# MLP down projection: Strassen left-operand sums computed in the up phase and passed through DRAM, with the final row output regrouped on the Vector engine

A Trainium2 kernel in Tile, reviewed for correctness before it was run.

## The reference

~~~python
import math
import jax
import jax.numpy as jnp
from jax import lax
import numpy as np
D_MODEL = 1024
BATCH = 1
SEQ = 1024
DEPTH = 1
HYENA_WIDTH = D_MODEL // 2
ATTN_WIDTH = D_MODEL - HYENA_WIDTH
ATTN_HEAD_DIM = 64
ATTN_HEADS = ATTN_WIDTH // (2 * ATTN_HEAD_DIM)
IN_WIDTH = 3 * HYENA_WIDTH + 3 * ATTN_WIDTH
FILTER_EMB_DIM = 33
FILTER_ORDER = 64
FILTER_TARGET = 1e-2
FILTER_FAST_DECAY_PCT = 0.3
FILTER_SLOW_DECAY_PCT = 1.5
D_FF = 4 * D_MODEL
ROPE_THETA = 10000.0
Q_BLOCK = 128
NORM_EPS = 1e-6
SUBLN_EPS = 1e-5
kernel_name = 'hybrid_hyena_diffattn_encoder_block'
F32 = jnp.float32
def rms_norm(x, gain, eps=NORM_EPS):
    xf = x.astype(F32)
    y = xf * lax.rsqrt(jnp.mean(xf * xf, axis=-1, keepdims=True) + eps)
    return (y * gain.astype(F32)).astype(x.dtype)
def short_conv_centred(u, w, b):
    L = u.shape[1]
    up = jnp.pad(u, ((0, 0), (1, 1), (0, 0)))
    return up[:, 0:L] * w[0] + up[:, 1:L + 1] * w[1] + up[:, 2:L + 2] * w[2] + b
def hyena_positional_features(L):
    bands = (FILTER_EMB_DIM - 1) // 2
    t = jnp.linspace(0.0, 1.0, L, dtype=F32)[:, None]
    w = (2.0 * math.pi / L) * jnp.arange(L, dtype=F32)[:, None]
    f = jnp.linspace(1e-4, bands - 1, bands, dtype=F32)[None, :]
    fw = f * w
    return jnp.concatenate([t, jnp.cos(fw), -jnp.sin(fw)], axis=-1)
def hyena_decay_window(L):
    t = jnp.linspace(0.0, 1.0, L, dtype=F32)[:, None]
    max_decay = math.log(FILTER_TARGET) / FILTER_FAST_DECAY_PCT
    min_decay = math.log(FILTER_TARGET) / FILTER_SLOW_DECAY_PCT
    deltas = jnp.linspace(min_decay, max_decay, HYENA_WIDTH, dtype=F32)[None, :]
    return jnp.exp(-t * jnp.abs(deltas))
def implicit_filters(z, decay, w1, b1, w2, b2, w3, b3, w4, freq):
    freq = freq.astype(F32)
    h = jnp.sin(freq * (z @ w1.astype(F32) + b1.astype(F32)))
    h = jnp.sin(freq * (h @ w2.astype(F32) + b2.astype(F32)))
    h = jnp.sin(freq * (h @ w3.astype(F32) + b3.astype(F32)))
    h = (h @ w4.astype(F32)).reshape(z.shape[0], 2, HYENA_WIDTH)
    h = h * decay[:, None, :]
    return h[:, 0], h[:, 1]
def fft_conv(u, h):
    L = u.shape[1]
    n = 2 * L
    uf = jnp.fft.rfft(u, n=n, axis=1)
    hf = jnp.fft.rfft(h, n=n, axis=0)
    return jnp.fft.irfft(uf * hf[None], n=n, axis=1)[:, :L]
def bidirectional_long_conv(u, h_fwd, h_bwd, bias):
    u32 = u.astype(F32)
    y_fwd = fft_conv(u32, h_fwd)
    y_bwd = jnp.flip(fft_conv(jnp.flip(u32, axis=1), h_bwd), axis=1)
    return y_fwd + y_bwd + u32 * bias.astype(F32)
def hyena_mixer(u, conv_w, conv_b, h_fwd, h_bwd, filt_bias):
    u = short_conv_centred(u, conv_w, conv_b)
    x0, x1, v = jnp.split(u, 3, axis=-1)
    y = bidirectional_long_conv(v * x1, h_fwd, h_bwd, filt_bias)
    return (y * x0.astype(F32)).astype(u.dtype)
def rope_tables(L):
    inv = ROPE_THETA ** (-jnp.arange(0, ATTN_HEAD_DIM, 2, dtype=F32) / ATTN_HEAD_DIM)
    ang = jnp.arange(L, dtype=F32)[:, None] * inv[None, :]
    ang = jnp.concatenate([ang, ang], axis=-1)
    return jnp.cos(ang), jnp.sin(ang)
def apply_rope(x, cos, sin):
    x = x.astype(F32)
    x1, x2 = jnp.split(x, 2, axis=-1)
    rot = jnp.concatenate([-x2, x1], axis=-1)
    return x * cos[None, :, None, None, :] + rot * sin[None, :, None, None, :]
def differential_attention(q, k, v, lam):
    B, S = q.shape[0], q.shape[1]
    nb = S // Q_BLOCK
    qb = q.reshape(B, nb, Q_BLOCK, ATTN_HEADS, 2, ATTN_HEAD_DIM).transpose(1, 0, 3, 4, 2, 5)
    kt = k.transpose(0, 2, 3, 1, 4)
    vt = v.astype(F32).transpose(0, 2, 1, 3)
    def block(q_blk):
        s = jnp.einsum('bhcqd,bhcsd->bhcqs', q_blk, kt)
        p = jax.nn.softmax(s, axis=-1)
        w = p[:, :, 0] - lam * p[:, :, 1]
        return jnp.einsum('bhqs,bhse->bhqe', w, vt)
    o = lax.map(block, qb)
    return o.transpose(1, 0, 3, 2, 4).reshape(B, S, ATTN_HEADS, 2 * ATTN_HEAD_DIM)
def setup_inputs(seed: int = 0) -> dict:
    key = jax.random.key(seed)
    ks = jax.random.split(key, 32)
    def nrm(k, shape, std):
        return std * jax.random.normal(k, shape, F32)
    def gain(k, n):
        return 1.0 + nrm(k, (DEPTH, n), 0.01)
    return {
        'x': jax.random.normal(ks[0], (BATCH, SEQ, D_MODEL), F32),
        'attn_pre_gain': gain(ks[1], D_MODEL),
        'attn_post_gain': gain(ks[2], D_MODEL),
        'w_in': nrm(ks[3], (DEPTH, D_MODEL, IN_WIDTH), D_MODEL ** -0.5),
        'conv_w': nrm(ks[4], (DEPTH, 3, 3 * HYENA_WIDTH), 3 ** -0.5),
        'conv_b': nrm(ks[5], (DEPTH, 3 * HYENA_WIDTH), 0.02),
        'filt_w1': nrm(ks[6], (DEPTH, FILTER_EMB_DIM, FILTER_ORDER), FILTER_EMB_DIM ** -0.5),
        'filt_b1': nrm(ks[7], (DEPTH, FILTER_ORDER), 0.1),
        'filt_w2': nrm(ks[8], (DEPTH, FILTER_ORDER, FILTER_ORDER), FILTER_ORDER ** -0.5),
        'filt_b2': nrm(ks[9], (DEPTH, FILTER_ORDER), 0.1),
        'filt_w3': nrm(ks[10], (DEPTH, FILTER_ORDER, FILTER_ORDER), FILTER_ORDER ** -0.5),
        'filt_b3': nrm(ks[11], (DEPTH, FILTER_ORDER), 0.1),
        'filt_w4': nrm(ks[12], (DEPTH, FILTER_ORDER, 2 * HYENA_WIDTH), 0.02),
        'filt_freq': 1.0 + nrm(ks[13], (DEPTH, FILTER_ORDER), 0.01),
        'filt_bias': nrm(ks[14], (DEPTH, HYENA_WIDTH), 1.0),
        'lam_q1': nrm(ks[15], (DEPTH, ATTN_HEAD_DIM), 0.1),
        'lam_k1': nrm(ks[16], (DEPTH, ATTN_HEAD_DIM), 0.1),
        'lam_q2': nrm(ks[17], (DEPTH, ATTN_HEAD_DIM), 0.1),
        'lam_k2': nrm(ks[18], (DEPTH, ATTN_HEAD_DIM), 0.1),
        'subln_gain': gain(ks[19], 2 * ATTN_HEAD_DIM),
        'w_out': nrm(ks[20], (DEPTH, HYENA_WIDTH + ATTN_WIDTH, D_MODEL), (HYENA_WIDTH + ATTN_WIDTH) ** -0.5),
        'mlp_pre_gain': gain(ks[21], D_MODEL),
        'mlp_post_gain': gain(ks[22], D_MODEL),
        'w_up': nrm(ks[23], (DEPTH, D_MODEL, D_FF), D_MODEL ** -0.5),
        'w_down': nrm(ks[24], (DEPTH, D_FF, D_MODEL), D_FF ** -0.5),
    }
def reference(x, attn_pre_gain, attn_post_gain, w_in, conv_w, conv_b, filt_w1, filt_b1, filt_w2, filt_b2,
              filt_w3, filt_b3, filt_w4, filt_freq, filt_bias, lam_q1, lam_k1, lam_q2, lam_k2, subln_gain,
              w_out, mlp_pre_gain, mlp_post_gain, w_up, w_down):
    B, S, _ = x.shape
    z = hyena_positional_features(S)
    decay = hyena_decay_window(S)
    cos, sin = rope_tables(S)
    scale = ATTN_HEAD_DIM ** -0.5
    for l in range(DEPTH):
        h = rms_norm(x, attn_pre_gain[l])
        proj = h @ w_in[l]
        u_hy = proj[..., :3 * HYENA_WIDTH]
        q, k, v = jnp.split(proj[..., 3 * HYENA_WIDTH:], 3, axis=-1)
        h_fwd, h_bwd = implicit_filters(z, decay, filt_w1[l], filt_b1[l], filt_w2[l], filt_b2[l],
                                        filt_w3[l], filt_b3[l], filt_w4[l], filt_freq[l])
        y_hy = hyena_mixer(u_hy, conv_w[l], conv_b[l], h_fwd, h_bwd, filt_bias[l])
        q = apply_rope(q.reshape(B, S, ATTN_HEADS, 2, ATTN_HEAD_DIM), cos, sin) * scale
        k = apply_rope(k.reshape(B, S, ATTN_HEADS, 2, ATTN_HEAD_DIM), cos, sin)
        v = v.reshape(B, S, ATTN_HEADS, 2 * ATTN_HEAD_DIM)
        lam_init = 0.8 - 0.6 * math.exp(-0.3 * l)
        lam = (jnp.exp(jnp.sum(lam_q1[l].astype(F32) * lam_k1[l].astype(F32)))
               - jnp.exp(jnp.sum(lam_q2[l].astype(F32) * lam_k2[l].astype(F32))) + lam_init)
        o = differential_attention(q, k, v, lam)
        o = rms_norm(o, subln_gain[l], SUBLN_EPS) * (1.0 - lam_init)
        y_attn = o.reshape(B, S, ATTN_WIDTH).astype(x.dtype)
        mix = jnp.concatenate([y_hy, y_attn], axis=-1) @ w_out[l]
        x = x + rms_norm(mix, attn_post_gain[l])
        h = rms_norm(x, mlp_pre_gain[l])
        y = jnp.square(jax.nn.relu(h @ w_up[l])) @ w_down[l]
        x = x + rms_norm(y, mlp_post_gain[l])
    return x
_first_inputs = setup_inputs
def setup_inputs(seed=0):
    import zlib
    import numpy as np
    out = dict(_first_inputs(seed))
    spreads = {}
    factors = {'attn_pre_gain': 10.722,
     'attn_post_gain': 38.949,
     'filt_freq': 8.0,
     'lam_k1': 21.609,
     'lam_k2': 37.626,
     'subln_gain': 64.0,
     'mlp_pre_gain': 52.516,
     'mlp_post_gain': 61.947,
     'conv_b': 5.595,
     'lam_q1': 5.043,
     'lam_q2': 3.303}
    for name, (base, spread) in spreads.items():
        noise = np.random.default_rng([zlib.crc32(name.encode()), seed]).standard_normal(out[name].shape)
        drawn = base * np.exp(spread * noise) if base else spread * noise
        out[name] = jnp.asarray(drawn.astype(out[name].dtype))
    for name, factor in factors.items():
        out[name] = (out[name] * factor).astype(out[name].dtype)
    return out
_narrow_inputs = setup_inputs
def setup_inputs(seed=0):
    out = dict(_narrow_inputs(seed))
    wider = {'attn_post_gain': 5.67,
     'lam_k2': 12.0,
     'subln_gain': 12.0,
     'mlp_pre_gain': 6.35,
     'mlp_post_gain': 7.49}
    for name, times in wider.items():
        mean = out[name].mean()
        out[name] = (mean + times * (out[name] - mean)).astype(out[name].dtype)
    return out
_drawn_inputs = setup_inputs
def setup_inputs(seed=0):
    import zlib
    import numpy as np
    out = dict(_drawn_inputs(seed))
    spreads = {}
    factors = {'lam_k2': 8.0, 'subln_gain': 8.0, 'conv_b': 2.673}
    for name, (base, spread) in spreads.items():
        noise = np.random.default_rng([zlib.crc32(name.encode()), seed]).standard_normal(out[name].shape)
        drawn = base * np.exp(spread * noise) if base else spread * noise
        out[name] = jnp.asarray(drawn.astype(out[name].dtype))
    for name, factor in factors.items():
        out[name] = (out[name] * factor).astype(out[name].dtype)
    return out
~~~

## The kernel before

This version passed the check below.

Parts that the change does not touch are left out, as marked.

~~~python
import math
import concourse.bass as bass
import concourse.tile as tile
from concourse import mybir
from concourse.masks import make_identity
from concourse._compat import with_exitstack
F32 = mybir.dt.float32
F32R = mybir.dt.float32r
I32 = mybir.dt.int32
AF = mybir.ActivationFunctionType
ALU = mybir.AluOpType
AX = mybir.AxisListType
PSUM = bass.MemoryType.PSUM
P = 128
D = 1024
L = 1024
KT = D // P
HW = 512
NH = 4
DH = 64
NF = 32
EPS = 1e-6
SUB_EPS = 1e-5
ORDER = (4, 8, "mlp", 5, 9, "s0", 6, 10, "s1", 7, 11)
LAG = 2
LAG2 = 4
CONV_LAG = 8.0
EHS = "PV"
EWG = ("VPPVVVVVV", "PPVVVVVVV")
EWU = ("V" * 9, "V" * 9)
EUV = "VPVPVPVV"
ELV = "PP"
EIV = "PPP"
EYC = "AP"
EWO = "PP"
EWL = "AV"
WL = 5
PSTEP = (11, 12, 15, 16, 19, 20, 23, 24)
VSTEP = (0, 1, 2, 3, 4, 5, 6, 7)
WSTEP = (25, 26, 27, 28, 29, 31, 32, 33)
NB = (1, 3)
LAGW = 2
SPL = (2, 1)
LDI = 3
STK = 3
TAIL = ((0, 0, (0, 1)), (1, 0, (2, 3)), (2, 0, (4, 5)), (3, 0, (6,)), (4, 1, (0, 1, 2, 3)), (5, 0, (7,)), (5, 1, (4, 5, 6, 7)))
LASTCUT = ((0, 512), (512, 256), (768, 256))
ET = mybir.EngineType
MAN = {ET.PE, ET.DVE, ET.Activation}
HALF = math.sqrt(0.5)
LAM_INIT = 0.8 - 0.6 * math.exp(0.0)
MAGIC = 12582912.0
PI_LO = 3.1415925
# ... lines 54 to 57 left out
def encoder_block(ctx, tc, a, out):
# ... lines 59 to 61 left out
    V = nc.vector
    G = nc.gpsimd
    cp = ctx.enter_context(tc.tile_pool(name="cp", bufs=1))
    sm = ctx.enter_context(tc.tile_pool(name="sm", bufs=4))
    S = ctx.enter_context(tc.tile_pool(name="S", bufs=1))
    ps = ctx.enter_context(tc.tile_pool(name="ps", bufs=1, space=PSUM))
    turn = [0]
    NBUF = {"A": 32, "B": 12, "W": 6, "T": 8, "U": 6}
    def slot(tag, shape, dt, name):
        return S.tile(shape, dt, tag=tag, bufs=NBUF[tag], name=name)
    def bank(name, tag=None):
# ... lines 73 to 75 left out
        return ps.tile([P, 512], F32, tag=tag, bufs=2 if tag == "t" else 1, name=name)
    def bank2(name):
        return ps.tile([P, 1024], F32, tag="b2", bufs=2, name=name)
    def f32(t):
        return t.bitcast(F32)
    def rsqrt(v, n, name):
        r = sm.tile([P, n], F32, tag=f"rs_r{n}", bufs=2, name=name + "_r")
        h = sm.tile([P, n], F32, tag=f"rs_h{n}", bufs=2, name=name + "_h")
        t = sm.tile([P, n], F32, tag=f"rs_t{n}", bufs=2, name=name + "_t")
# ... lines 85 to 96 left out
    def mean_rstd(ssq, n, name):
        v = sm.tile([P, n], F32, tag="rs_v", name=name + "_v")
        r = sm.tile([P, n], F32, tag="rs_r", name=name + "_r")
        t = sm.tile([P, n], F32, tag="rs_t", name=name + "_t")
# ... lines 101 to 117 left out
    eps_t = cp.tile([P, 1], F32, name="eps_t")
    V.memset(eps_t, EPS)
    warm = cp.tile([P, 1], F32, name="warm")
    act(out=warm, in_=eps_t, func=AF.Sqrt)
    ident = cp.tile([P, P], F32, name="ident")
    make_identity(nc, ident)
    ones = cp.tile([P, 1], F32, name="ones")
# ... lines 125 to 145 left out
    cols = cp.tile([P, 64], F32, name="cols")
    sub8 = cp.tile([P, 1], F32, name="sub8")
    gcols = cp.tile([P, 8], F32, name="gcols")
    def load_cols(t, to):
        n = t.shape[0]
        colp = bank("colp")
# ... lines 152 to 207 left out
    ssq = cp.tile([P, 8], F32, name="ssq")
# ... lines 209 to 286 left out
    SLOT = [((0, 2, 1, 3)[j % 4], j // 4) for j in range(8)]
# ... lines 288 to 290 left out
    RE, IM = slice(0, 256), slice(256, 512)
    ADD, SUB, MUL = ALU.add, ALU.subtract, ALU.mult
# ... lines 293 to 364 left out
    def filter_mlp():
# ... lines 366 to 391 left out
        wsd = slot("B", [P, 2, HW], F32, "wsd")
        V.tensor_tensor(out=wsd[:, 0, :], in0=w4[:, 0, :], in1=w4[:, 1, :], op=ALU.add)
        V.tensor_tensor(out=wsd[:, 1, :], in0=w4[:, 0, :], in1=w4[:, 1, :], op=ALU.subtract)
        ws = [cp.tile([P, 2, HW], F32R, tag=f"gb{s + 1}", name=f"ws{s}") for s in range(2)]
        rounded("A", ws[0], wsd)
        less("P", ws[1], wsd, ws[0])
        hs = [sm.tile([P, 512], F32R, tag="gr", bufs=2, name=f"h3{g}") for g in range(2)]
# ... lines 399 to 405 left out
    def filter_spectrum(hf):
        dec = []
        for i in range(2):
            t = slot("T", [P, 4, 256], F32, f"dec{hf}_{i}")
            nc.sync.dma_start(out=t, in_=a["c_decay"][4 * i:4 * i + 4, :, hf * 256:hf * 256 + 256].rearrange("t p c -> p t c"))
            dec.append(t)
        fb = slot("T", [1, 256], F32, f"fb{hf}")
        nc.sync.dma_start(out=fb, in_=a["filt_bias"][:, hf * 256:hf * 256 + 256])
        hsd = [[slot("B", [P, 2, 2, 256], F32R, f"hsd{hf}_{j}_{s}") for s in range(2)] for j in range(4)]
        for i in range(8):
# ... lines 416 to 424 left out
            if i == 0:
                V.tensor_tensor(out=t[0:1, 0, :], in0=t[0:1, 0, :], in1=fb, op=ALU.add)
            j, rt = SLOT[i]
            act(out=hsd[j][0][:, rt], in_=t, func=AF.Copy)
# ... lines 429 to 443 left out
    def conv_unit(hf, uv):
        c0, nm = hf * 256, f"u{hf}"
        bk, cp_ = {}, {}
        def fetch(j, copy=None):
# ... lines 448 to 450 left out
            if copy:
                cp_[j] = sm.tile([P, 512], F32, tag="gr", bufs=2, name=f"{copy}{j}{nm}")
# ... lines 453 to 460 left out
        def filters(kt):
            out = []
            for m in range(2):
                g = slot("T", [P, 2, 2, 256], F32, f"G{m}{nm}{kt}")
                nc.sync.dma_start(out=g.rearrange("p s c n -> p s (c n)"), in_=g_dram[hf][2 * kt + m])
                out.append(g)
            return out
        fetch(4, "ce")
# ... lines 469 to 486 left out
        for t, n, w, op in ((ex, 0, 0, ADD), (ex, 1, 0, SUB), (ey, 0, 1, SUB), (ey, 1, 1, ADD)):
            tt("V", t[:, n, :], ev0[:, w, :], ev1[:, w, :], op)
            yield T512
        gs = filters(0)
        oc = yield from sum_diff_(1, "o" + nm)
        od = yield from sum_diff_(3, "o" + nm)
# ... lines 493 to 505 left out
        for o_, i_, c_, op in ((nx, RE, 0, SUB), (nx, IM, 1, ADD), (ex, RE, 0, ADD), (ex, IM, 1, SUB)):
            tt("V", o_[:, 1, i_], ex[:, 1, i_], cr0[c_], op)
            yield T256
        yield from unit_product(0, hf, (nx, ex), gs)
        gs = filters(1)
        oo = pairs(f"oo{nm}")
        V.scalar_tensor_tensor(out=oo[:, 0, RE], in0=cr1[0], scalar=-1.0, in1=a1[:, RE], op0=MUL, op1=SUB)
        yield T256
        tt("V", oo[:, 0, IM], cr1[1], a1[:, IM], SUB)
# ... lines 515 to 520 left out
        for o_, sgs in ((ny, (-HALF, HALF)), (ey, (HALF, -HALF))):
            for n, sg in enumerate(sgs):
                V.scalar_tensor_tensor(out=o_[:, n, :], in0=oo[:, n, :], scalar=sg, in1=ey[:, n, :], op0=MUL, op1=ADD)
                yield T512
        yield from unit_product(1, hf, (ny, ey), gs)
    def unit_product(kt, hf, X, gs):
        u = 2 * kt + hf
        nm = f"u{hf}{kt}"
        for m in range(2):
            g = gs[m]
            x = X[m].rearrange("p s (c n) -> p s c n", c=2)
            t2 = slot("T", [P, 2, 2, 256], F32, f"t2{m}{nm}")
# ... lines 533 to 539 left out
            yield T512
            V.tensor_tensor(out=x[:, :, 1, :], in0=x[:, :, 1, :], in1=t2[:, :, 1, :], op=ALU.add)
            yield T512
        ab = slot("T", [P, 2, 512], F32, f"ab{nm}")
        df = slot("T", [P, 2, 512], F32, f"df{nm}")
        y0, y1, y2, y3 = (X[m][:, s] for m, s in ((0, 0), (1, 0), (1, 1), (0, 1)))
        V.tensor_tensor(out=ab[:, 0, :], in0=y0, in1=y1, op=ALU.add)
        yield T512
        V.tensor_tensor(out=ab[:, 1, :], in0=y2, in1=y3, op=ALU.add)
        yield T512
        V.tensor_tensor(out=df[:, 0, :], in0=y0, in1=y1, op=ALU.subtract)
# ... lines 551 to 556 left out
        for m, t in ((0, ab), (1, df)):
            V.tensor_tensor(out=pq[m][:, 0, :], in0=t[:, 0, :], in1=t[:, 1, :], op=ALU.add)
            yield T512
            V.tensor_tensor(out=pq[m][:, 1, :], in0=t[:, 0, :], in1=t[:, 1, :], op=ALU.subtract)
# ... lines 561 to 564 left out
    for step in ORDER:
        if step == "mlp":
            hs3, ws4 = filter_mlp()
        elif step in ("s0", "s1"):
            if not fwd:
                load_fwd()
            filter_spectrum(int(step[1]))
        else:
            convs[step] = short_conv(step, "U", f"sc{step}")
            if step >= 8:
                x1c = convs[step - 4]
                V.tensor_tensor(out=x1c, in0=x1c, in1=convs[step], op=ALU.mult)
                uvT.append(x1c)
    uv = [[slot("B", [P, 2, HW], F32R, f"uv{j}_{s}") for s in range(2)] for j in range(4)]
    def turn_uv():
        order = (4, 0, 6, 2, 5, 1, 7, 3)
        tps = {}
        def turn(j):
            tp = tps[j] = bank(f"uvt{j}")
            for c in range(4):
                nc.tensor.transpose(out=tp[:, c * P:(c + 1) * P], in_=uvT[c][:, j * P:(j + 1) * P], identity=ident)
            act(out=uv[SLOT[j][0]][0][:, SLOT[j][1], :], in_=tp, func=AF.Copy)
        turn(order[0])
        for n, j in enumerate(order):
# ... lines 589 to 592 left out
            yield T512
    qk_dram = [tc.dram_tile([NH, 2, 2, DH, L], F32, name=f"qk{t}") for t in range(2)]
    rope = [cp.tile([P, L], F32, tag=f"gb{i + 1}", name=f"rope{i}") for i in range(2)]
    for i in range(2):
        nc.sync.dma_start(out=rope[i], in_=a["c_rope"][i])
    def turned_by(t, out, pt, table):
        if t == 0:
            V.scalar_tensor_tensor(out=out, in0=pt, scalar=DH ** -0.5, in1=table, op0=MUL, op1=MUL)
        else:
            V.tensor_tensor(out=out, in0=pt, in1=table, op=MUL)
    x0_dram = [tc.dram_tile([P, L], F32, name=f"x0d{c}") for c in range(4)]
    dft_done = [-1]
    clock = {"PE": 0.0, "DVE": CONV_LAG}
    beside = []
    def step_pe(us):
        clock["PE"] += us
        while beside and clock["DVE"] < clock["PE"]:
            try:
                clock["DVE"] += next(beside[0])
# ... lines 612 to 673 left out
    def v_weights(pr):
        ws = []
        for kh in range(2):
            nm = f"wv{pr}{kh}"
            raw = slot("B", [P, 4, 256], F32, nm + "_raw")
            nc.sync.dma_start(out=raw, in_=a["w_in"][0].rearrange("(k p) n -> p k n", p=P)[:, 4 * kh:4 * kh + 4, 2560 + pr * 256:2816 + pr * 256])
            ws.append(col_split_as(raw, nm, "B", [P, 4, 256], ELV[pr]))
        return ws
    def v_tile(pr, ws, i, pt, col):
# ... lines 683 to 689 left out
    def v_out(pr, i, n, pt):
        if (pr, i // 4) not in vv:
            vv[pr, i // 4] = slot("B", [P, 4, 256], F32, f"v{pr}{i // 4}")
        act(out=vv[pr, i // 4][:, i % 4:i % 4 + n, :].rearrange("p i e -> p (i e)"), in_=pt[:, 0:256 * n], func=AF.Copy)
    wv = [v_weights(0)]
    for i in range(0, 8, 2):
# ... lines 696 to 698 left out
        v_out(0, i, 2, pt)
    wv.append(v_weights(1))
    ycat = [[[None, None] for _ in range(2)] for _ in range(8)]
    def ycat_tile(c):
# ... lines 703 to 722 left out
    def inverse_split(j, hf):
        ra, rb = pqs[j, hf, "raw"]
        q = pqs[j, hf, 0]
        if j == 0:
            tt(EIV[0], q, ra, rb, ADD)
            yield
            tt(EIV[1], ra, ra, rb, SUB)
        elif j == 2:
            tt(EIV[0], q[:, RE], ra[:, RE], rb[:, IM], SUB)
            tt(EIV[0], q[:, IM], ra[:, IM], rb[:, RE], ADD)
# ... lines 733 to 735 left out
        else:
            sm_, df_ = (IM, RE) if j == 1 else (RE, IM)
            sd = sm.tile([P, 512], F32, tag="gr", bufs=2, name=f"sd{j}{hf}")
# ... lines 739 to 741 left out
            if j == 1:
                V.scalar_tensor_tensor(out=q, in0=sd, scalar=HALF, in1=ra, op0=MUL, op1=ADD)
                yield
                V.scalar_tensor_tensor(out=ra, in0=sd, scalar=-HALF, in1=ra, op0=MUL, op1=ADD)
            else:
                for z, sg in ((RE, -HALF), (IM, HALF)):
                    V.scalar_tensor_tensor(out=q[:, z], in0=sd[:, z], scalar=sg, in1=ra[:, z], op0=MUL, op1=ADD)
                    V.scalar_tensor_tensor(out=ra[:, z], in0=sd[:, z], scalar=-sg, in1=ra[:, z], op0=MUL, op1=ADD)
                    yield
    def inverse(j, hf):
# ... lines 752 to 773 left out
    lsum = cp.tile([P, 2], F32, name="lsum")
    lprod = slot("B", [P, 2, DH], F32, "lprod")
    for n in range(2):
        V.tensor_tensor(out=lprod[:, n, :], in0=lamv[:, 2 * n, :], in1=lamv[:, 2 * n + 1, :], op=ALU.mult)
    V.tensor_reduce(out=lsum, in_=lprod, axis=AX.X, op=ALU.add)
    lexp = cp.tile([P, 2], F32, name="lexp")
    act(out=lexp, in_=lsum, func=AF.Exp)
    nlam = cp.tile([P, 1], F32, name="nlam")
# ... lines 782 to 796 left out
    def score(n):
        hd, qt = divmod(n, 8)
        nm = f"{hd}_{qt}"
        if qt == 0:
            soft[hd, "r0"] = sm.tile([P, 8], F32, tag="r0s", name=f"r0s{hd}")
        soft["m", n] = sm.tile([P, 2], F32, tag="nmax", name="nm" + nm)
        soft["r", n] = sm.tile([P, 2], F32, tag="r1", name="r1" + nm)
# ... lines 804 to 827 left out
    def mix(n):
        pp, r1 = [soft["p", n, e] for e in range(2)], soft["r", n]
        V.scalar_tensor_tensor(out=pp[0], in0=pp[1], scalar=r1[:, 1:2], in1=pp[0], op0=ALU.mult, op1=ALU.add)
    def weights_t(n):
        wt = soft["wt", n] = slot("T", [P, 2, 512], F32, f"wt{n}")
# ... lines 833 to 839 left out
    def values(n):
        h, i = divmod(n, 4)
        hd = h // 2
        if i == 0:
            soft["ov", h] = bank(f"o{h}", "o")
            if h % 2 == 0:
                soft["ss", hd] = sm.tile([P, 8], F32, tag="oss", name=f"oss{hd}")
# ... lines 847 to 859 left out
    def norm_scale(hd, hfs):
        n, c0 = 4 * len(hfs), 4 * hfs[0]
        v = sm.tile([P, n], F32, tag=f"rs_v{n}", bufs=2, name=f"vsl{hd}{c0}")
        r0s = soft[hd, "r0"][:, c0:c0 + n]
        V.scalar_tensor_tensor(out=v, in0=r0s, scalar=SUB_EPS, in1=r0s, op0=ALU.mult, op1=ALU.mult)
        yield
        V.scalar_tensor_tensor(out=v, in0=soft["ss", hd][:, c0:c0 + n], scalar=1.0 / P, in1=v, op0=ALU.mult, op1=ALU.add)
        yield
        r = yield from rsqrt(v, n, f"sl{hd}{c0}")
        for z, hf in enumerate(hfs):
            osb = soft["o", 2 * hd + hf]
# ... lines 871 to 876 left out
    def norm_t(h):
        tp = soft["ot", h] = bank(f"ot{h}", "x")
        for i in range(4):
            nc.tensor.transpose(out=tp[:, i * P:(i + 1) * P], in_=soft["o", h][:, 1, i * P:(i + 1) * P], identity=ident)
    def norm_hi(h):
        hd, hf = divmod(h, 2)
# ... lines 883 to 885 left out
    def norm_lo(h):
        yd = ycat[4 + h // 2][h % 2]
        V.scalar_tensor_tensor(out=yd[1], in0=soft["ot", h], scalar=sub8, in1=f32(yd[0]), op0=MUL, op1=SUB)
    wo = {}
    def out_weights(k, eng):
# ... lines 891 to 893 left out
        for h_ in range(2):
            sl = slice(h_ * 512, h_ * 512 + 512)
            raw = sm.tile([P, 512], F32, tag="gr", bufs=2, name=f"wo_raw{k}{h_}")
            nc.sync.dma_start(out=raw, in_=a["w_out"][0, k * P:(k + 1) * P, sl])
            rounded(eng[0], hi[:, sl], raw)
            less(eng[1], lo[:, sl], raw, hi[:, sl])
    pieces = [(j, hf) for j in range(4) for hf in range(2)]
    load_stacks(0)
    NQ = 8 * NH
    mixed = {}
    def out_product(i, cs):
        hf, q0 = i // 4, (i % 4) * P
        if i not in mixed:
            mixed[i] = bank2(f"mix{i}")
        for c in cs:
            for n, (s, o) in enumerate(((0, 0), (0, 1), (1, 0))):
                for mh in range(2):
                    sl = slice(mh * 512, mh * 512 + 512)
                    mm(out=mixed[i][:, sl], lhsT=ycat[c][hf][s][:, q0:q0 + P], rhs=wo[c][o][:, sl],
                       start=(c == 0 and n == 0), stop=(c == 7 and n == 2))
    plan = {}
    slow = {}
    def at(n, fn, *args):
        plan.setdefault(n, []).append((fn, args))
    def run(n, *fns):
        for fn, args in plan.get(n, ()):
# ... lines 920 to 1011 left out
    gb1 = cp.tile([P, D], F32, tag="gb1", name="gb1")
    nc.sync.dma_start(out=gb1, in_=a["attn_post_gain"].broadcast_to([P, D]))
    gb2 = cp.tile([P, D], F32, tag="gb2", name="gb2")
    nc.sync.dma_start(out=gb2, in_=a["mlp_pre_gain"].broadcast_to([P, D]))
    SINGLE = ("tt", "ox")
    x1_dram = [tc.dram_tile([P, D], F32, name=f"x1d{i}") for i in range(8)]
    h2T = [None] * 8
    res, junks, turned = {}, {}, {}
    def post_load(i):
        xt = slot("T", [P, D], F32, f"xr{i}")
        nc.sync.dma_start(out=xt, in_=xv[i])
        res[i] = (xt, slot("B", [P, D], F32, f"mt{i}"), sm.tile([P, 2], F32, tag="sq", name=f"sq{i}"))
    def post_square(i):
        xt, t, sq = res[i]
        junk = sm.tile([P, D], mybir.dt.bfloat16, tag="gr", bufs=2, name=f"ms{i}")
        junks[i] = junk
        act(out=junk, in_=mixed[i], func=AF.Square, accum_out=sq[:, 0:1])
        V.tensor_tensor(out=t, in0=mixed[i], in1=gb1, op=ALU.mult)
        r = mean_rstd(sq[:, 0:1], 1, f"pn{i}")
        V.scalar_tensor_tensor(out=xt, in0=t, scalar=r, in1=xt, op0=ALU.mult, op1=ALU.add)
        nc.sync.dma_start(out=x1_dram[i], in_=xt)
    def post_norm(i):
        xt, t, sq = res[i]
        act(out=junks[i], in_=xt, func=AF.Square, accum_out=sq[:, 1:2])
        V.tensor_tensor(out=t, in0=xt, in1=gb2, op=ALU.mult)
        r = mean_rstd(sq[:, 1:2], 1, f"n2{i}")
        V.tensor_scalar(out=t, in0=t, scalar1=r, scalar2=None, op0=ALU.mult)
    def norm2_t(i):
# ... lines 1040 to 1050 left out
    XB = {}
    XF = {}
# ... lines 1053 to 1057 left out
    def norm2_split(i):
# ... lines 1059 to 1071 left out
        b12 = sm.tile([P, 512], F32, tag="gr", bufs=2, name=f"b12{i}")
# ... lines 1073 to 1077 left out
        for k in range(4):
            V.tensor_tensor(out=XF["T3"][k][:, q], in0=turned[i][1][:, k * P:(k + 1) * P], in1=b12[:, k * P:(k + 1) * P], op=SUB)
        for k in range(4):
            V.tensor_tensor(out=XF["T1"][k][:, q], in0=XF["T1"][k][:, q], in1=f32(h2T[k][1][:, q]), op=SUB)
    def x_second():
        XF["T2"] = XF["T4"] = x_tiles2("T2f", "T", F32)
        for k in range(4):
            V.tensor_tensor(out=XF["T2"][k], in0=XF["B22"][k], in1=XF["T1"][k], op=SUB)
    def x_fourth():
        for s_, op in ((0, SUB), (1, ADD)):
            for k in range(4):
                x, y = f32(XB["B21"][s_][k]), XF["T2"][k]
                V.tensor_tensor(out=y, in0=(x, y)[s_], in1=(y, x)[s_], op=op)
    def x_split(nm):
        XB[nm] = [x_tiles(nm + "h"), x_tiles2(nm + "l", "B") if nm in ("T3", "T4") else x_tiles(nm + "l")]
        for k in range(4):
            act(out=XB[nm][0][k], in_=XF[nm][k], func=AF.Copy)
            less("V", XB[nm][1][k], XF[nm][k], XB[nm][0][k])
    NP = NF // 2
    EARLY = 6
    gd = [tc.dram_tile([P, L], F32, name=f"gu{f}") for f in range(NF)]
    XOF = {1: "B11", 2: "B21", 3: "B22", 4: "T4", 5: "T1", 6: "T2", 7: "T3"}
    WOF = {1: "A11", 2: "A12", 3: "S4", 4: "A22", 5: "S1", 6: "S2", 7: "S3"}
    WTAG = {"A11": "W", "A12": "W", "A22": "W", "S1": "B", "S2": "B", "S3": "B", "S4": "T"}
    wp, uraw, xb2, bx, gts, early = {}, {}, {}, {}, {}, {}
    def first_weights(p, tag, eng="P"):
        raw = col_raw(a["w_up"][0], 2 * p, f"wu{p}", tag)
        return raw
    def first_split(p, raw, tag, eng="P"):
        if tag == "A":
            for n, z in (("A11", 0), ("A12", 1)):
                hi, lo = (slot("A", [P, 4, P], F32R, f"wu{p}{n}{s_}") for s_ in range(2))
                act(out=hi, in_=raw[:, 4 * z:4 * z + 4, :], func=AF.Copy)
                less(eng, lo, raw[:, 4 * z:4 * z + 4, :], hi)
                wp[p, n] = hi, lo
            return
        hi, lo = col_split_as(raw, f"wu{p}", tag, [P, KT, P], eng)
        for n, z in (("A11", 0), ("A12", 1)):
            wp[p, n] = hi[:, 4 * z:4 * z + 4, :], lo[:, 4 * z:4 * z + 4, :]
    def up_raws(p):
        uraw[p] = []
        for z in range(2):
            raw = slot("U", [P, 4, 256], F32, f"wur{p}{z}")
            nc.sync.dma_start(out=raw, in_=a["w_up"][0].rearrange("(k p) n -> p k n", p=P)[:, 4 * z:4 * z + 4, p * 256:p * 256 + 256])
            uraw[p].append(raw)
    def block(p, n):
        return uraw[p][int(n[2]) - 1][:, :, (int(n[1]) - 1) * P:int(n[1]) * P]
    def piece(p, n):
        t = slot("W" if n == "S4" and p < 2 else WTAG[n], [P, 2, 4, P], F32R, f"w{n}_{p}")
        wp[p, n] = t[:, 0], t[:, 1]
        return t
# ... lines 1129 to 1133 left out
    OVER = {"S1": "A22", "S3": "A21", "S2": "A11", "S4": "A12"}
    def sums(p, eng="V"):
        e = G if eng == "P" else V
        a11, a12, a21, a22 = (block(p, n) for n in ("A11", "A12", "A21", "A22"))
        e.tensor_tensor(out=a22, in0=a21, in1=a22, op=ADD)
        e.tensor_tensor(out=a21, in0=a11, in1=a21, op=SUB)
        e.tensor_tensor(out=a11, in0=a22, in1=a11, op=SUB)
        e.tensor_tensor(out=a12, in0=a12, in1=a11, op=SUB)
    def split(p, n, eng="V"):
        piece(p, n)
# ... lines 1144 to 1146 left out
    def product(p, m, out):
        w, x = wp[p, WOF[m]], XB[XOF[m]]
        for k in range(4):
            for n, (s_, o) in enumerate(((0, 0), (0, 1), (1, 0))):
                mm(out=out, lhsT=w[s_][:, k, :], rhs=x[o][k],
                   start=(m in (1, 2, 5) and k == 0 and n == 0), stop=(k == 3 and n == 2), skip_group_check=m in (3, 4, 6, 7))
    def squared(c):
        V.scalar_tensor_tensor(out=c, in0=c, scalar=0.0, in1=c, op0=ALU.max, op1=ALU.mult)
    def store(f, t, h=None):
        sl = slice(0, L) if h is None else slice(512 * h, 512 * h + 512)
        nc.gpsimd.dma_start(out=gd[f][:, sl], in_=t)
    def xbank(p):
        if p in (4, 5):
            if p not in xb2:
                xb2[p] = bank(f"ux{p}", "t")
            return xb2[p]
        q, half = (p % 2, p // 2) if p < 4 else (p, 0)
        if q not in xb2:
            xb2[q] = bank2(f"ux{q}")
        return xb2[q][:, 512 * half:512 * half + 512]
    def early_sum(p):
        if p >= 4:
            if p not in early:
                early[p] = sm.tile([P, 512], F32, tag="gr", bufs=2, name=f"gc{p}")
            return early[p]
        if p // 2 not in early:
            early[p // 2] = cp.tile([P, 2, 512], F32, tag=f"gb{p // 2 + 1}", name=f"gc{p // 2}")
        return early[p // 2][:, p % 2, :]
    def rows1(p):
        if p not in gts:
            gts[p] = [slot("U", [P, 2, 512], F32, f"ga{p}"), None]
        return gts[p][0]
    def rows2(p):
        if gts[p][1] is None:
            gts[p][1] = cp.tile([P, 2, 512], F32, tag=f"gb{p % 2 + 1}", name=f"gb_{p}")
        return gts[p][1]
    def m1(p):
        product(p, 1, xbank(p))
        c = early_sum(p) if p < EARLY else rows1(p)[:, 0, :]
        act(out=c, in_=xbank(p), func=AF.Copy)
    def m2(p):
        y = bank(f"uy{p}", "ox"[p % 2] if p < EARLY else "t")
        product(p, 2, y)
        c = early_sum(p) if p < EARLY else rows1(p)[:, 0, :]
        V.tensor_tensor(out=c, in0=y, in1=c, op=ADD)
        squared(c)
        if p < EARLY:
            store(2 * p, c, 0)
    def m6(p):
        product(p, 6, xbank(p))
        act(out=rows1(p)[:, 1, :], in_=xbank(p), func=AF.Copy)
    def m5(p):
        bx[p] = bank(f"uz{p}", "ox"[p % 2])
        product(p, 5, bx[p])
    def m7(p):
        product(p, 7, xbank(p))
        c = rows2(p)[:, 1, :]
        act(out=c, in_=xbank(p), func=AF.Copy)
        V.tensor_tensor(out=c, in0=bx[p], in1=c, op=ADD)
        squared(c)
    def m4(p):
        product(p, 4, xbank(p))
        c = rows2(p)[:, 0, :]
        act(out=c, in_=xbank(p), func=AF.Relu)
        V.tensor_tensor(out=c, in0=xbank(p), in1=c, op=MUL)
        store(2 * p + 1, rows2(p).rearrange("p h n -> p (h n)"))
    def m3(p):
        product(p, 3, bx[p])
        c = rows1(p)[:, 1, :]
        V.tensor_tensor(out=c, in0=bx[p], in1=c, op=ADD)
        squared(c)
        if p < EARLY:
            store(2 * p, c, 1)
        else:
            store(2 * p, rows1(p).rearrange("p h n -> p (h n)"))
    PC = 4
    NCH = NP // PC
    SEQ = [(c, m) for c in range(NCH) for m in ((1, 2, 6, 5, 3, 7, 4) if c == NCH - 1 else (1, 2, 6, 5, 7, 3, 4))]
    DOF = {1: ("A11", "B11"), 2: ("A12", "B21"), 3: ("S4", "B22"), 4: ("A22", "T4"), 5: ("S1", "T1"), 6: ("S2", "T2"), 7: ("S3", "T3")}
    SUMS = {0: (("S1", "A21", ADD, "A22", None), ("S2", "S1", SUB, "A11", None),
                ("T1", "B12", SUB, "B11", "B11"), ("T2", "B22", SUB, "T1", None)),
            1: (("S4", "A12", SUB, "S2", "A12"),),
            2: (("S3", "A11", SUB, "A21", "A21"), ("T3", "B22", SUB, "B12", "B12")),
            3: (("T4", "B21", SUB, "T2", "B21"),)}
    ACC = {1: "C11", 2: "C11", 6: "C12", 3: "C12", 5: "C22", 7: "C22", 4: "C21"}
    blk, dp, acc, dbank, seen = {}, {}, {}, {}, set()
    def down_raws(p, z):
        far = z == 1 and p % PC >= 2
        g = slot("B" if far else "U", [P, 2, 512], F32, f"dg{p}{z}")
        nc.sync.dma_start(out=g.rearrange("p h n -> p (h n)"), in_=gd[2 * p + z])
        w = slot("B" if far else "W", [P, 2, 512], F32, f"dw{p}{z}")
        nc.sync.dma_start(out=w.rearrange("p h n -> p (h n)"), in_=a["w_down"][0, (2 * p + z) * P:(2 * p + z + 1) * P, :])
        for h in range(2):
            blk[p, f"A{h + 1}{z + 1}"] = g[:, h, :]
            blk[p, f"B{z + 1}{h + 1}"] = w[:, h, :]
    def down_sums(p, n):
        for to, x, op, y, over in SUMS.get(n, ()):
            out_ = blk[p, over] if over else slot("A", [P, 512], F32, f"d{to}{p}")
            V.tensor_tensor(out=out_, in0=blk[p, x], in1=blk[p, y], op=op)
            blk[p, to] = out_
    def down_split(p, m):
        for nm, tag in zip(DOF[m], "TB"):
            t = slot(tag, [P, 2, 512], F32R, f"dp{nm}{p}")
            dp[p, nm] = t[:, 0, :], t[:, 1, :]
            act(out=t[:, 0, :], in_=blk[p, nm], func=AF.Copy)
            less("V", t[:, 1, :], blk[p, nm], t[:, 0, :])
    def down_bank(c, m, tp):
        if m in (1, 4, 6, 7):
            if (c, "x", tp) not in dbank:
                dbank[c, "x", tp] = bank(f"dx{c}{tp}", "ttox"[tp])
            return dbank[c, "x", tp]
        k = "y" if m == 2 else "z"
        if (c, k, tp % 2) not in dbank:
            dbank[c, k, tp % 2] = bank2(f"d{k}{c}{tp % 2}")
        return dbank[c, k, tp % 2][:, 512 * (tp // 2):512 * (tp // 2) + 512]
    def down_mm(c, m, j, tp):
        p = PC * c + j
        g, w = (dp[p, n] for n in DOF[m])
        for n, (s_, o) in enumerate(((0, 0), (0, 1), (1, 0))):
            mm(out=down_bank(c, m, tp), lhsT=g[s_][:, tp * P:tp * P + P], rhs=w[o],
               start=(m in (1, 2, 5) and j == 0 and n == 0), stop=(j == PC - 1 and n == 2), skip_group_check=m in (3, 4, 6, 7))
    def down_out(c, m, tp):
        nm = ACC[m]
        first = (nm, tp) not in acc
        if first:
            acc[nm, tp] = slot("A", [P, 512], F32, f"ya{nm}{tp}")
        y = acc[nm, tp]
        if first:
            nc.scalar.copy(out=y, in_=down_bank(c, m, tp))
        else:
            V.tensor_tensor(out=y, in0=down_bank(c, m, tp), in1=y, op=ADD)
        if c == NCH - 1 and m in (2, 3, 7, 4):
            half_out(tp + (4 if nm[1] == "2" else 0), int(nm[2]) - 1, y, m == 4 and tp == 3)
    fin = {}
    def half_out(i, mh, y, last):
        if i not in fin:
            xt = slot("W", [P, D], F32, f"xo{i}")
            nc.sync.dma_start(out=xt, in_=x1_dram[i])
            fin[i] = xt, slot("U", [P, D], F32, f"ot{i}"), sm.tile([P, 4], F32, tag="sq", name=f"so{i}")
        xt, t, sq = fin[i]
        sl = slice(mh * 512, mh * 512 + 512)
        junk = sm.tile([P, 512], F32, tag="gr", bufs=2, name=f"os_{i}{mh}")
        act(out=junk, in_=y, func=AF.Square, accum_out=sq[:, mh:mh + 1])
        (V if last else G).tensor_tensor(out=t[:, sl], in0=y, in1=gb3[:, sl], op=MUL)
        if i in seen:
            V.tensor_tensor(out=sq[:, 2:3], in0=sq[:, 0:1], in1=sq[:, 1:2], op=ADD)
            r = mean_rstd(sq[:, 2:3], 1, f"on{i}")
            for h in range(2):
                s2 = slice(h * 512, h * 512 + 512)
                V.scalar_tensor_tensor(out=xt[:, s2], in0=t[:, s2], scalar=r, in1=xt[:, s2], op0=MUL, op1=ADD)
                nc.sync.dma_start(out=ov[i][:, s2], in_=xt[:, s2])
        seen.add(i)
    with tc.manual_schedule(engines=MAN | {ET.Pool}):
        fr = {}
        for i in range(8):
            post_load(i)
            if i not in mixed:
                out_product(i, range(KT))
            if i == 4:
                fr[0] = first_weights(0, "B")
            if i == 6:
                fr[1] = first_weights(1, "B")
            if i == 7:
                for p in (2, 3):
                    fr[p] = first_weights(p, "W")
                fr[4] = first_weights(4, "B")
                up_raws(0)
                fr[5] = first_weights(5, "B")
                first_split(1, fr[1], "A")
            back = range(2) if i == 2 else (i - 1,) if i > 2 else ()
            for b in back:
                norm2_t(b)
            post_square(i)
# ... lines 1320 to 1346 left out
        sums(0)
        split(0, "S1")
        m2(4)
        x_split("T2")
        m1(5)
        split(0, "S2")
        m2(5)
        x_split("T3")
        split(0, "S3")
        m5(0)
        direct(1, "A22")
        sums(1)
        split(1, "S1")
        m6(0)
        split(1, "S2")
        x_split("B22")
        split(1, "S3")
        split(0, "S4")
        up_raws(2)
        m7(0)
# ... lines 1367 to 1372 left out
        sums(2)
        split(2, "S1")
        m7(1)
        split(2, "S2")
        split(1, "S4")
        up_raws(3)
        m4(0)
        for p in range(2, EARLY):
            m5(p)
            split(p, "S3")
            if p + 1 == EARLY:
                direct(p + 1, "A11")
# ... lines 1385 to 1388 left out
            if p + 1 < EARLY:
                split(p + 1, "S1")
            m3(p - 1)
            split(p, "S4")
            up_raws(p + 2)
            m7(p)
            if p + 1 < EARLY:
                split(p + 1, "S2")
            m4(p - 1)
        for p in range(EARLY, NP):
            more = p + 1 < NP
            if more and p > EARLY:
                up_raws(p + 1)
            m1(p)
            if not more:
                for z in range(2):
                    for j in range(PC):
                        down_raws(j, z)
            split(p, "S2")
            if p < NP - 1:
                m4(p - 1)
                split(p, "S1")
                m2(p)
            else:
                split(p, "S1")
                m2(p)
                m4(p - 1)
            split(p, "S3")
            m3(p - 1)
            split(p, "S4")
            m6(p)
            if more:
                direct(p + 1, "A11")
            else:
                down_split(0, 1)
            m5(p)
            if more:
                direct(p + 1, "A12")
            else:
                down_split(1, 1)
            m7(p)
            if more:
                direct(p + 1, "A22")
                sums(p + 1)
        down_split(2, 1)
        m3(NP - 1)
        down_split(3, 1)
        m4(NP - 1)
    gb3 = cp.tile([P, D], F32, tag="gb1", name="gb3")
    nc.sync.dma_start(out=gb3, in_=a["mlp_post_gain"].broadcast_to([P, D]))
    with tc.manual_schedule(engines=MAN):
        for n, (c, m) in enumerate(SEQ):
            idx = n % 7
            wide = c == NCH - 1 and idx >= 3
            for j in range(PC):
                if wide:
                    for j2 in range(PC):
                        down_mm(c, m, j2, j)
                else:
                    for tp in range(4):
                        down_mm(c, m, j, tp)
                if n + 1 < len(SEQ):
                    c2, m2_ = SEQ[n + 1]
                    down_split(PC * c2 + j, m2_)
                    down_sums(PC * c + j, idx)
                    if c + 1 < NCH and idx in (3, 5):
                        down_raws(PC * c + PC + j, (idx - 3) // 2)
                if wide:
                    down_out(c, m, j)
            if not wide:
                for tp in range(4):
                    down_out(c, m, tp)
def _round12(x):
    import numpy as np
    u = np.ascontiguousarray(x, np.float32).view(np.uint32).astype(np.uint64)
    u = (u + 0x7FF + ((u >> 12) & 1)) & ~np.uint64(0xFFF)
    return u.astype(np.uint32).view(np.float32)
def _constants():
    import numpy as np
    f4 = np.float32
    tau = (8 * np.arange(P)[None, :] + np.arange(8)[:, None]).reshape(-1)
    th = 2.0 * np.pi / 2048.0
    kk = np.arange(P)
    def parts(m):
        hi = _round12(m)
        return np.stack([hi, _round12(m - hi.astype(np.float64))])
    fwd = np.zeros((4, P, 2, 2, 2, P), f4)
    for j in range(8):
        ang = th * np.outer(8 * np.arange(P) + j, kk + 0.5)
        for cs, m in enumerate((np.cos(ang), np.sin(ang))):
            fwd[j // 2, :, j % 2, cs] = parts(m).transpose(1, 0, 2)
    inv = np.zeros((4, P, 2, 2, P), f4)
    for j in range(8):
        ang = th * np.outer(kk + 0.5, 8 * np.arange(P) + j)
# ... lines 1483 to 1503 left out
_INS = ["x", "attn_pre_gain", "attn_post_gain", "w_in", "conv_w", "conv_b", "filt_w1", "filt_b1", "filt_w2", "filt_b2",
        "filt_w3", "filt_b3", "filt_w4", "filt_freq", "filt_bias", "lam_q1", "lam_k1", "lam_q2", "lam_k2", "subln_gain",
        "w_out", "mlp_pre_gain", "mlp_post_gain", "w_up", "w_down"]
def kernel(**inputs):
# ... lines 1508 to 1514 left out
    for name, v in host.items():
        arrays[f"in_{name}_dram"] = v
        args[name] = nc.dram_tensor(f"in_{name}_dram", v.shape, mybir.dt.from_np(v.dtype), kind="ExternalInput").ap()
    out = nc.dram_tensor("out_0_dram", (1, L, D), F32, kind="ExternalOutput").ap()
# ... lines 1519 to 1523 left out
~~~

## The change

The Strassen–Winograd down projection spends Vector time rebuilding S1 to S4 from the activated rows. For pairs 8 to 15 the change computes those sums right after the up products, while the rows are still in SBUF. It stores S3 in place of A21 and puts S1, S2 and S4 in a new DRAM tile that the down phase loads with `load_sums`. With that Vector time freed, the gain multiply of the last norm moves from Pool to Vector. Finished rows are collected in `whole` and written out by `rows_out` one step later, so the residual chain does not stall the current evacuation.

~~~diff
--- before.py
+++ after.py
@@ -1095,8 +1095,10 @@
             less("V", XB[nm][1][k], XF[nm][k], XB[nm][0][k])
     NP = NF // 2
     EARLY = 6
     gd = [tc.dram_tile([P, L], F32, name=f"gu{f}") for f in range(NF)]
+    SG = 8
+    gsd = {p: tc.dram_tile([P, 3, 512], F32, name=f"gs{p}") for p in range(SG, NP)}
     XOF = {1: "B11", 2: "B21", 3: "B22", 4: "T4", 5: "T1", 6: "T2", 7: "T3"}
     WOF = {1: "A11", 2: "A12", 3: "S4", 4: "A22", 5: "S1", 6: "S2", 7: "S3"}
     WTAG = {"A11": "W", "A12": "W", "A22": "W", "S1": "B", "S2": "B", "S3": "B", "S4": "T"}
     wp, uraw, xb2, bx, gts, early = {}, {}, {}, {}, {}, {}
@@ -1216,10 +1218,23 @@
         V.tensor_tensor(out=c, in0=bx[p], in1=c, op=ADD)
         squared(c)
         if p < EARLY:
             store(2 * p, c, 1)
-        else:
+        elif p < SG:
             store(2 * p, rows1(p).rearrange("p h n -> p (h n)"))
+    def row_sums(p):
+        if p < SG:
+            return
+        (a11, a21), (a12, a22) = ([t[:, h, :] for h in range(2)] for t in (rows1(p), rows2(p)))
+        gs = slot("B", [P, 2, 512], F32, f"gs{p}")
+        g4 = slot("B", [P, 512], F32, f"g4{p}")
+        V.tensor_tensor(out=gs[:, 0, :], in0=a21, in1=a22, op=ADD)
+        V.tensor_tensor(out=a21, in0=a11, in1=a21, op=SUB)
+        V.tensor_tensor(out=gs[:, 1, :], in0=gs[:, 0, :], in1=a11, op=SUB)
+        V.tensor_tensor(out=g4, in0=a12, in1=gs[:, 1, :], op=SUB)
+        store(2 * p, rows1(p).rearrange("p h n -> p (h n)"))
+        nc.gpsimd.dma_start(out=gsd[p][:, 0:2, :], in_=gs)
+        nc.gpsimd.dma_start(out=gsd[p][:, 2, :], in_=g4)
     PC = 4
     NCH = NP // PC
     SEQ = [(c, m) for c in range(NCH) for m in ((1, 2, 6, 5, 3, 7, 4) if c == NCH - 1 else (1, 2, 6, 5, 7, 3, 4))]
     DOF = {1: ("A11", "B11"), 2: ("A12", "B21"), 3: ("S4", "B22"), 4: ("A22", "T4"), 5: ("S1", "T1"), 6: ("S2", "T2"), 7: ("S3", "T3")}
@@ -1228,20 +1243,28 @@
             1: (("S4", "A12", SUB, "S2", "A12"),),
             2: (("S3", "A11", SUB, "A21", "A21"), ("T3", "B22", SUB, "B12", "B12")),
             3: (("T4", "B21", SUB, "T2", "B21"),)}
     ACC = {1: "C11", 2: "C11", 6: "C12", 3: "C12", 5: "C22", 7: "C22", 4: "C21"}
-    blk, dp, acc, dbank, seen = {}, {}, {}, {}, set()
+    blk, dp, acc, dbank = {}, {}, {}, {}
     def down_raws(p, z):
         far = z == 1 and p % PC >= 2
         g = slot("B" if far else "U", [P, 2, 512], F32, f"dg{p}{z}")
         nc.sync.dma_start(out=g.rearrange("p h n -> p (h n)"), in_=gd[2 * p + z])
         w = slot("B" if far else "W", [P, 2, 512], F32, f"dw{p}{z}")
         nc.sync.dma_start(out=w.rearrange("p h n -> p (h n)"), in_=a["w_down"][0, (2 * p + z) * P:(2 * p + z + 1) * P, :])
         for h in range(2):
-            blk[p, f"A{h + 1}{z + 1}"] = g[:, h, :]
+            blk[p, "S3" if (z, h) == (0, 1) and p >= SG else f"A{h + 1}{z + 1}"] = g[:, h, :]
             blk[p, f"B{z + 1}{h + 1}"] = w[:, h, :]
+    def load_sums(p, ns):
+        if p >= SG:
+            for n in ns:
+                nm = ("S1", "S2", "S4")[n]
+                t = blk[p, nm] = slot("A", [P, 512], F32, f"d{nm}{p}")
+                nc.sync.dma_start(out=t, in_=gsd[p][:, n, :])
     def down_sums(p, n):
         for to, x, op, y, over in SUMS.get(n, ()):
+            if to[0] == "S" and p >= SG:
+                continue
             out_ = blk[p, over] if over else slot("A", [P, 512], F32, f"d{to}{p}")
             V.tensor_tensor(out=out_, in0=blk[p, x], in1=blk[p, y], op=op)
             blk[p, to] = out_
     def down_split(p, m):
@@ -1275,28 +1298,33 @@
             nc.scalar.copy(out=y, in_=down_bank(c, m, tp))
         else:
             V.tensor_tensor(out=y, in0=down_bank(c, m, tp), in1=y, op=ADD)
         if c == NCH - 1 and m in (2, 3, 7, 4):
-            half_out(tp + (4 if nm[1] == "2" else 0), int(nm[2]) - 1, y, m == 4 and tp == 3)
-    fin = {}
-    def half_out(i, mh, y, last):
-        if i not in fin:
+            half_out(tp + (4 if nm[1] == "2" else 0), int(nm[2]) - 1, y)
+    fin, whole = {}, []
+    def half_out(i, mh, y):
+        first = i not in fin
+        if first:
             xt = slot("W", [P, D], F32, f"xo{i}")
             nc.sync.dma_start(out=xt, in_=x1_dram[i])
             fin[i] = xt, slot("U", [P, D], F32, f"ot{i}"), sm.tile([P, 4], F32, tag="sq", name=f"so{i}")
         xt, t, sq = fin[i]
         sl = slice(mh * 512, mh * 512 + 512)
         junk = sm.tile([P, 512], F32, tag="gr", bufs=2, name=f"os_{i}{mh}")
         act(out=junk, in_=y, func=AF.Square, accum_out=sq[:, mh:mh + 1])
-        (V if last else G).tensor_tensor(out=t[:, sl], in0=y, in1=gb3[:, sl], op=MUL)
-        if i in seen:
+        V.tensor_tensor(out=t[:, sl], in0=y, in1=gb3[:, sl], op=MUL)
+        if not first:
+            whole.append(i)
+    def rows_out():
+        for i in whole:
+            xt, t, sq = fin[i]
             V.tensor_tensor(out=sq[:, 2:3], in0=sq[:, 0:1], in1=sq[:, 1:2], op=ADD)
             r = mean_rstd(sq[:, 2:3], 1, f"on{i}")
             for h in range(2):
                 s2 = slice(h * 512, h * 512 + 512)
                 V.scalar_tensor_tensor(out=xt[:, s2], in0=t[:, s2], scalar=r, in1=xt[:, s2], op0=MUL, op1=ADD)
                 nc.sync.dma_start(out=ov[i][:, s2], in_=xt[:, s2])
-        seen.add(i)
+        whole.clear()
     with tc.manual_schedule(engines=MAN | {ET.Pool}):
         fr = {}
         for i in range(8):
             post_load(i)
@@ -1414,8 +1442,9 @@
                 m2(p)
                 m4(p - 1)
             split(p, "S3")
             m3(p - 1)
+            row_sums(p - 1)
             split(p, "S4")
             m6(p)
             if more:
                 direct(p + 1, "A11")
@@ -1433,8 +1462,9 @@
         down_split(2, 1)
         m3(NP - 1)
         down_split(3, 1)
         m4(NP - 1)
+        row_sums(NP - 1)
     gb3 = cp.tile([P, D], F32, tag="gb1", name="gb3")
     nc.sync.dma_start(out=gb3, in_=a["mlp_post_gain"].broadcast_to([P, D]))
     with tc.manual_schedule(engines=MAN):
         for n, (c, m) in enumerate(SEQ):
@@ -1452,13 +1482,19 @@
                     down_split(PC * c2 + j, m2_)
                     down_sums(PC * c + j, idx)
                     if c + 1 < NCH and idx in (3, 5):
                         down_raws(PC * c + PC + j, (idx - 3) // 2)
+                        if idx == 5:
+                            load_sums(PC * c + PC + j, (0, 1))
+                    if idx == 0:
+                        load_sums(PC * c + j, (2,))
                 if wide:
+                    rows_out()
                     down_out(c, m, j)
             if not wide:
                 for tp in range(4):
                     down_out(c, m, tp)
+        rows_out()
 def _round12(x):
     import numpy as np
     u = np.ascontiguousarray(x, np.float32).view(np.uint32).astype(np.uint64)
     u = (u + 0x7FF + ((u >> 12) & 1)) & ~np.uint64(0xFFF)
~~~

## The check

The check is the build for the chip, then a run in the instruction-level simulator with its race detector on. The run must end, and the outputs must be finite and agree with the reference within bounds. The ways it can end:

A. it passes
B. a data race: two accesses to the same memory (SBUF, PSUM or DRAM) that nothing orders, a PSUM bank conflict among them
C. a semaphore race: a wait that different increments can meet, or an increment or clear that is not ordered with a wait and can change what the wait sees
D. deadlock or hang: instructions wait on each other for ever, whether the build finds the cycle, the simulator stops, or the run times out
E. NaN or inf turns up in an output or on the way
F. wrong values: finite, but they differ from the reference by more than the check allows
G. a read of memory that was never written or still holds another tile's data, or an access out of bounds
H. the build refuses the kernel: no space, an operand or instruction that the hardware rules do not allow, or a check of the builder such as low-precision accumulation
I. the chip stops the program with an error

## The review, before the run

**Algebra: safe.** `row_sums` forms S1 = A21+A22, S3 = A11−A21 in place, S2 = S1−A11 and S4 = A12−S2. S1 reads `a21` before it is overwritten. `down_raws` renames the second half of `gd[2p]` to "S3" for p ≥ 8, and `down_sums` skips only the S entries. All names in `DOF` exist when they are split: S1 and S2 are loaded at idx 5 of the previous chunk, S4 at idx 0. `row_sums` runs for p = 8..14 in the loop and for 15 after it, each time after m3 and m4.

**DRAM order: safe.** `gsd` is a tracked `dram_tile` like `gd`. For p ≥ 8, `gd[2p]` still has one store per pair.

**Tag A (32 slots): exactly full.** There are 16 accumulators, plus S1, S2, T2 and S4 for four pairs, so 32. The previous chunk's sums are dead by idx 5, where the next loads begin.

**Tag B (12 slots) at p = 15: tight but live.** T3/T4 low parts take 4, far raws 4, S1–S3 3, and `gs14` and `g414` 2, which makes 13. The elided X tiles could add to this. `g414` can wait for PE to finish m6(15), which frees S2(15) and needs no later Vector work.

**rows1, rows2 and gb tags: safe.** The next writer of each parity comes after the corresponding `row_sums`.

**`sq` (4 buffers) and `whole`: safe.** Row 3 is flushed at idx 5, j = 0, before row 4 asks for its tile.

**Tag U (6 slots) in the last chunk: the least trusted place.** `down_raws` puts six tiles of chunk 3 in U: `dg120`, `dg130`, `dg140`, `dg150` (z = 0) and `dg121`, `dg131` (z = 1, not far). That is all of `NBUF["U"]`.

Their last uses follow the last chunk's order (1, 2, 6, 5, 3, 7, 4):
- Each z = 0 tile holds S3, which `down_split(p, 7)` reads at idx 4.
- Each z = 1 tile holds A22, which `down_split(p, 4)` reads at idx 5.
- Both reads end in `less("V", t[:, 1, :], blk[p, nm], t[:, 0, :])`, a Vector instruction.

Rows 0 to 3 get their first half at idx 1, because m = 2 passes `m in (2, 3, 7, 4)`. There `half_out` makes `slot("U", [P, D], F32, f"ot{i}")`, and the first write of that tile is the gain multiply.

Before the change, that write was on `G` for every half except the very last. The down phase is `tc.manual_schedule(engines=MAN)`, and MAN holds PE, DVE and Activation but not Pool. The Pool multiply could therefore wait until idx 4 released a `dg` tile while Vector kept going.

Now it is `V.tensor_tensor(out=t[:, sl], in0=y, in1=gb3[:, sl], op=MUL)`, at a fixed place in Vector's order at idx 1. It needs a U slot, and all six are held. Each can be released only after a Vector `less` at idx 4 or 5, which stands behind the blocked multiply. Vector waits on itself.

Precomputing the sums does not relieve this. S3 still lives in the z = 0 tiles and A22 in the z = 1 tiles. Deferring `rows_out` moves only the later reads of `ot`, not its first write.

`xo{i}` in the full W tag does not have this problem. Its first write is an SP DMA, outside the manual engines, and its first Vector read comes in `rows_out` after the idx 4 split has freed a `dw` tile.

The cycle is over slots, so the build should find it while scheduling, before any value is computed.

Chances: A 7%, B 1%, C 1%, D 86%, E 1%, F 1%, G 1%, H 2%, I 0%.

Forecast: D

## The result

The version deadlocked.

~~~text
DeadlockException: Deadlock detected!
Tile xo0_10301 (needed by I-10302, InstDMACopy from kernel.py::1308) is waiting for a slot of tag 'W' of pool 'S' (bufs=6); all of that tag's slots are held by dw120_9791, dw121_9962, dw130_9814, dw131_9988, dw140_9837, dw150_9860.
Tile ot0_10303 (needed by I-10307, InstTensorTensor from kernel.py::1314) is waiting for a slot of tag 'U' of pool 'S' (bufs=6); all of that tag's slots are held by dg120_9789, dg121_9960, dg130_9812, dg131_9986, dg140_9835, dg150_9858.
If the tiles on a line above must be live at the same time, raise bufs= for their tag or give some of them another tag.
  line 1555, in kernel: with tile.TileContext(nc, schedule_with_timeline_sim=True) as tc:
~~~

## The repair

A later version passed the same check. Against the failing version:

~~~diff
--- before.py
+++ after.py
@@ -1292,20 +1292,22 @@
         nm = ACC[m]
         first = (nm, tp) not in acc
         if first:
             acc[nm, tp] = slot("A", [P, 512], F32, f"ya{nm}{tp}")
         y = acc[nm, tp]
         if first:
             nc.scalar.copy(out=y, in_=down_bank(c, m, tp))
         else:
             V.tensor_tensor(out=y, in0=down_bank(c, m, tp), in1=y, op=ADD)
-        if c == NCH - 1 and m in (2, 3, 7, 4):
-            half_out(tp + (4 if nm[1] == "2" else 0), int(nm[2]) - 1, y)
+        if c == NCH - 1 and m in (3, 7, 4):
+            if m == 3:
+                half_out(tp, 0, acc["C11", tp])
+            half_out(tp + (0 if m == 3 else 4), int(nm[2]) - 1, y)
     fin, whole = {}, []
     def half_out(i, mh, y):
         first = i not in fin
         if first:
             xt = slot("W", [P, D], F32, f"xo{i}")
             nc.sync.dma_start(out=xt, in_=x1_dram[i])
             fin[i] = xt, slot("U", [P, D], F32, f"ot{i}"), sm.tile([P, 4], F32, tag="sq", name=f"so{i}")
         xt, t, sq = fin[i]
         sl = slice(mh * 512, mh * 512 + 512)
~~~

## Why

**The fault.** One line changed engine: `(V if last else G).tensor_tensor(out=t[:, sl], in0=y, in1=gb3[:, sl], op=MUL)` became `V.tensor_tensor(...)`. This multiply is the first write of the tile made by `slot("U", [P, D], F32, f"ot{i}")`, so it is the instruction that needs the slot. By the line numbers of the diff, kernel.py::1314 is this multiply and kernel.py::1308 is the load of `xo{i}`.

**Who holds U.** `NBUF["U"]` is 6. In chunk 2, `down_raws(PC * c + PC + j, (idx - 3) // 2)` loads chunk 3, at idx 3 for z = 0 and idx 5 for z = 1. Pairs 12 to 15 with z = 0 give `dg120`, `dg130`, `dg140`, `dg150`. With z = 1 the test `far` sends pairs 14 and 15 to B, which leaves `dg121` and `dg131`. These are the six names in the message.

**Code order.** The last chunk runs m = 1, 2, 6, 5, 3, 7, 4 at idx 0 to 6.
1. The holders are written in chunk 2.
2. The waiter comes at idx 1. `m in (2, 3, 7, 4)` admits m = 2, and tp = 0 asks for `ot0`.
3. The holders' last reads come later. The z = 0 tiles hold S3, which `down_split(p, 7)` reads during idx 4. The z = 1 tiles hold A22, which `down_split(p, 4)` reads during idx 5. Both splits contain `less("V", ...)`.

Vector is in `MAN`, so its order is fixed. The multiply waits for a U slot, and every release needs a Vector instruction that stands behind the multiply. That is the cycle. Earlier, the multiply sat on Pool, which `MAN` does not contain, so it could wait until idx 4 while Vector went on.

**The W line of the message.** `xo0` also waits, since T3 (over B12) and T4 (over B21) keep the six `dw` tiles until idx 4 and 5. Its writer is a sync DMA, and sync is not in `MAN`. Its first Vector reader, in `rows_out`, comes after the idx 4 split. The version before the change made the same request at the same point and passed. So this wait is stuck behind the U cycle and does not form one itself.

**The repair.** `m in (3, 7, 4)` and `if m == 3: half_out(tp, 0, acc["C11", tp])` move the first request to idx 4. There `down_split(12 + j, 7)` precedes `down_out(c, 3, j)` in each trip, so each j frees one `dg` and one `dw` just before one `ot` and one `xo` are asked for. At idx 5, the splits at j = 0 and 1 free `dg121` and `dg131`, and before row 4 asks for its tile `rows_out` has read `ot0` to `ot3`, so rows 4 to 7 have slots too.

`acc["C11", tp]` is final after m = 2, because `ACC` sends only m = 1 and 2 there, so the values are unchanged. This is a cure: each U request now follows, in Vector's order, the reads that free a slot for it.

`half_out(tp + (0 if m == 3 else 4), ...)` gives the same row index as before for m = 3, 7 and 4. `row_sums`, `load_sums`, `gsd` and the "S3" renaming are untouched by the repair and did not change how long the six `dg` tiles hold U. `rows_out` stays as it was.

**Not settled.** Putting the multiply back on Pool, or raising `bufs` for U, might also have worked; neither was run with the rest of the change. Whether the repair needed to move `xo` as well was not run separately.

## On a chip

The build stops before there is a program, so nothing runs on a chip. The wait is real, though: the Trainium skill's PSUM page says the Vector queue is strict FIFO, and its "Debugging Trainium Hangs" page lists unsatisfiable waits as a cause of hangs. The same order with hand-placed waits for the last read of a whole `dg` tile should therefore hang (not run). Without the wait, the idx 1 multiply writes `t[:, 0:512]`, which over a `dg` tile is the half of A11 or A12, whose splits stand earlier in Vector's order; S3 and A22 lie in the other half, so the wait protects the slot as a whole and not the bytes of that one write.

## The review in hindsight

The review named the cause, the letter and the line. The step that decided it was asking which instruction first writes `ot{i}` and on which engine, and then where the last reader of each U tile stands: "Each can be released only after a Vector `less` at idx 4 or 5, which stands behind the blocked multiply."

It counted the six holders by name, and the tool printed the same six. It also separated the W wait of `xo{i}` from the cycle, which the message alone does not do, since it lists both waits side by side.

It also saw that moving `rows_out` later touches only the later reads of `ot`, and that computing the sums early does not shorten the life of the `dg` tiles.

One place stayed open: tag B at p = 15 was counted as 13 against 12, with a remark that other tiles "could add to this". The repaired version passes with `row_sums` unchanged, so that count was no block.

## What to carry to other kernels

When an instruction moves from an engine the scheduler may reorder to one whose order is fixed by hand, check every tile that the instruction writes first. Count the holders of that tag at that point, and find the last read of each. If all slots of the tag are held and every release needs an instruction later on the same fixed-order engine, the build will deadlock, even though the same slot request passed on the old engine. Moving the first write behind the releasing reads removed the cycle here without more slots; after such a move, check that nothing placed before those reads needs the moved write, and that its inputs stay live until then.
